# A change to a kernel

A Trainium2 kernel in Tile. Each change is traced through the code before it is run; then its result is given, and at the end why.

## The inputs

From the reference program:

~~~python
D_MODEL = 1024
BATCH = 1
SEQ = 512
DEPTH = 1
MEM_LEN = 256
EPS = 1e-6
GDN_HEADS = 4
GDN_DK = 128
GDN_DV = 128
GDN_CONV = 4
GDN_CHUNK = 64
QK_A = GDN_HEADS * GDN_DK
V_A = GDN_HEADS * GDN_DV
QKV_A = 2 * QK_A + V_A
CONV_CH = 512
CONV_K = 31
XA_HEADS = 4
XA_DH = 128
XA_W = XA_HEADS * XA_DH
N_BRANCH = 3
FFN_DIM = 2816
FFN_CONV = 3
IN_DIM = QKV_A + GDN_HEADS + GDN_HEADS + V_A + 2 * CONV_CH + XA_W + N_BRANCH * D_MODEL
kernel_name = "hybrid_gdn_conformer_xattn_block"
_drawn_inputs = setup_inputs
def setup_inputs(seed: int = 0) -> dict:
    key = jax.random.key(seed)
    ks = jax.random.split(key, 32)
    f32 = jnp.float32
    L = DEPTH
    def nrm(k, shape, fan_in):
        return jax.random.normal(k, shape, f32) * (fan_in ** -0.5)
    def gain(k, shape):
        return 1.0 + 0.02 * jax.random.normal(k, shape, f32)
    def bias(k, shape):
        return 0.02 * jax.random.normal(k, shape, f32)
    dt = jnp.exp(jax.random.uniform(ks[5], (L, GDN_HEADS), f32, math.log(1e-3), math.log(1e-1)))
    return {
        'x': jax.random.normal(ks[0], (BATCH, SEQ, D_MODEL), f32),
        'mem': jax.random.normal(ks[1], (BATCH, MEM_LEN, D_MODEL), f32),
        'norm_mix': gain(ks[2], (L, D_MODEL)),
        'w_in': nrm(ks[3], (L, D_MODEL, IN_DIM), D_MODEL),
        'gdn_conv_w': nrm(ks[4], (L, GDN_CONV, QKV_A), GDN_CONV),
        'gdn_dt_bias': dt + jnp.log(-jnp.expm1(-dt)),
        'gdn_a_log': jnp.log(jax.random.uniform(ks[6], (L, GDN_HEADS), f32, 1.0, 16.0)),
        'gdn_norm': gain(ks[7], (L, GDN_DV)),
        'w_gdn_out': nrm(ks[8], (L, V_A, D_MODEL), V_A),
        'cc_glu_b': bias(ks[9], (L, 2 * CONV_CH)),
        'cc_dw_w': nrm(ks[10], (L, CONV_K, CONV_CH), CONV_K),
        'cc_dw_b': bias(ks[11], (L, CONV_CH)),
        'cc_ln_w': gain(ks[12], (L, CONV_CH)),
        'cc_ln_b': bias(ks[13], (L, CONV_CH)),
        'w_cc_out': nrm(ks[14], (L, CONV_CH, D_MODEL), CONV_CH),
        'mem_norm': gain(ks[15], (L, D_MODEL)),
        'w_mem_kv': nrm(ks[16], (L, D_MODEL, 2 * XA_W), D_MODEL),
        'w_xa_out': nrm(ks[17], (L, XA_W, D_MODEL), XA_W),
        'gate_b': bias(ks[18], (L, N_BRANCH * D_MODEL)),
        'w_o': nrm(ks[19], (L, D_MODEL, D_MODEL), D_MODEL),
        'norm_ffn': gain(ks[20], (L, D_MODEL)),
        'w_up': nrm(ks[21], (L, D_MODEL, 2 * FFN_DIM), D_MODEL),
        'ffn_dw_w': nrm(ks[22], (L, FFN_CONV, FFN_DIM), FFN_CONV),
        'ffn_dw_b': bias(ks[23], (L, FFN_DIM)),
        'w_down': nrm(ks[24], (L, FFN_DIM, D_MODEL), FFN_DIM),
        'norm_final': gain(ks[25], (D_MODEL,)),
    }
def setup_inputs(seed=0):
    import zlib
    import numpy as np
    out = dict(_drawn_inputs(seed))
    spreads = {}
    factors = {'norm_mix': 4.114,
     'gdn_norm': 8.0,
     'cc_glu_b': 32.901,
     'cc_dw_b': 23.786,
     'cc_ln_w': 58.944,
     'cc_ln_b': 64.0,
     'mem_norm': 8.0,
     'gate_b': 8.0,
     'norm_ffn': 13.792,
     'ffn_dw_b': 19.186,
     'norm_final': 7.821}
    for name, (base, spread) in spreads.items():
        noise = np.random.default_rng([zlib.crc32(name.encode()), seed]).standard_normal(out[name].shape)
        drawn = base * np.exp(spread * noise) if base else spread * noise
        out[name] = __import__('jax').numpy.asarray(drawn.astype(out[name].dtype))
    for name, factor in factors.items():
        out[name] = (out[name] * factor).astype(out[name].dtype)
    return out
~~~

## The kernel

This version passes the check below.

~~~python
from collections import deque
from contextlib import ExitStack
import numpy as np
import concourse.bass as bass
import concourse.tile as tile
from concourse import mybir
from concourse._compat import with_exitstack
F32 = mybir.dt.float32
F32R = mybir.dt.float32r
AF = mybir.ActivationFunctionType
ALU = mybir.AluOpType
AX = mybir.AxisListType
P = 128
S = 512
LAG = 2
POOLC = (5, 6)
POOLX = (2, 5)
XQ = 3
XV = 4
KA = 1
PM = 6
PX = 11
PX2 = 2
WARM = 10
NSLOT = 72
D = 1024
KD = D // P
M = 256
H = 4
NT = S // P
F = 2816
NJ = F // P
EPS = 1e-6
SCALE = 128.0 ** -0.5
NEG = -1e30
_VEC = [("nmix", KD), ("nmem", KD), ("gconv", 12 * 4), ("gnorm", 1), ("glub", 8), ("dww", 4 * 31), ("dwb", 4),
        ("lnw", 4), ("lnb", 4), ("gateb", 24), ("nffn", KD), ("fdw", NJ * 3), ("fdb", NJ), ("nfin", KD),
        ("dt", H), ("alog", H), ("wab", KD * 8)]
VOFF, _o = {}, 0
for _n, _w in _VEC:
    VOFF[_n] = (_o, _w)
    _o += _w
NVEC = _o
_CM = [("ident", P), ("cum", P), ("suf", P), ("one", P), ("mid", P), ("neg", P), ("blk", P), ("par", 64), ("sel8", 8), ("sel4", 4), ("fold", 8)]
COFF, _o = {}, 0
for _n, _w in _CM:
    COFF[_n] = (_o, _w)
    _o += _w
NCM = _o
@with_exitstack
def hybrid_kernel(ctx: ExitStack, tc: tile.TileContext, xT, memT, wall, vecs, cms, yT):
    nc = tc.nc
    PS = bass.MemoryType.PSUM
    const = ctx.enter_context(tc.tile_pool(name="const", bufs=1))
    tp = ctx.enter_context(tc.tile_pool(name="tp", bufs=1))
    wraw = ctx.enter_context(tc.tile_pool(name="wraw", bufs=4))
    wsp = ctx.enter_context(tc.tile_pool(name="wsp", bufs=4))
    cp = ctx.enter_context(tc.tile_pool(name="cp", bufs=1))
    dp = ctx.enter_context(tc.tile_pool(name="dp", bufs=1, space=bass.MemoryType.DRAM))
    psm = ctx.enter_context(tc.tile_pool(name="psm", bufs=3, space=PS))
    psg = ctx.enter_context(tc.tile_pool(name="psg", bufs=4, space=PS))
    pss = ctx.enter_context(tc.tile_pool(name="pss", bufs=1, space=PS))
    ctx.enter_context(tc.manual_schedule(engines={mybir.EngineType.PE, mybir.EngineType.SP}))
    uid = [0]
    def nm(p):
        uid[0] += 1
        return f"{p}{uid[0]}"
    slots = deque(range(NSLOT))
    owner = {}
    low = [99]
    def T(shape=(P, S), dt=F32, n="t"):
        i = slots.popleft()
        low[0] = min(low[0], len(slots))
        t = tp.tile(list(shape), dt, name=nm(n), tag=f"slot{i}")
        owner[t.tensor.name] = i
        return t
    def free(*ts):
        for t in ts:
            slots.append(owner.pop(t.tensor.name))
    def C(shape, dt=F32, n="c"):
        return cp.tile(list(shape), dt, name=nm(n))
    def MM():
        return psm.tile([P, S], F32, name=nm("mm"), tag="mm")
    def G(shape=(P, S)):
        return psg.tile(list(shape), F32, name=nm("g"), tag="g")
    def SM(shape):
        return pss.tile(list(shape), F32, name=nm("sm"), tag="sm")
    V, A, G_, PE = nc.vector, nc.scalar, nc.gpsimd, nc.tensor
    def f(t):
        return t.bitcast(F32)
    def sl(t):
        return slice(t * P, (t + 1) * P)
    phases = {}
    def act(ph, out, in_, func, **kw):
        i = A.activation(out, in_, func, **kw)
        for j in phases.get(ph - 1, ()):
            tc.add_manual_dep(i.ins, j.ins.name,
                              mybir.DependencyInfo(mybir.DependencyClass.NoSync, mybir.DependencyReason.DATA),
                              reason="table phase")
        phases.setdefault(ph, []).append(i)
    def MNE(o, i, w):
        V.tensor_scalar(o, i, w, None, op0=ALU.mult)
    def split(src, hi, lo, scale=None, eng=V):
        if scale is None:
            A.copy(hi, src)
            eng.tensor_tensor(lo, src, f(hi), op=ALU.subtract)
        else:
            A.activation(hi, src, AF.Copy, scale=scale)
            V.scalar_tensor_tensor(lo, src, scale, f(hi), op0=ALU.mult, op1=ALU.subtract)
    def run(main, *bgs):
        cnt = [0.0] * len(bgs)
        for _ in main:
            for i, (g, period) in enumerate(bgs):
                cnt[i] += 1
                while cnt[i] >= period:
                    cnt[i] -= period
                    next(g, None)
    def drain(g):
        n = 0
        for _ in g:
            n += 1
        if n: print("drained", n)
    def chain(*gs):
        for g in gs:
            yield from g
    def rr(*gs):
        gs = list(gs)
        while gs:
            for g in list(gs):
                try:
                    next(g)
                    yield
                except StopIteration:
                    gs.remove(g)
    def pause(n):
        for _ in range(n):
            yield
    vec = const.tile([P, NVEC], F32, name="vec")
    cm = const.tile([P, NCM], F32, name="cm")
    mraw = [T((P, 2, M), n="mraw") for _ in range(4)]
    nc.sync.dma_start(vec[:, :2 * KD], vecs[:, :2 * KD])
    def vc(n, i=0, w=1):
        o = VOFF[n][0]
        return vec[:, o + i:o + i + w]
    def cmat(n):
        o, w = COFF[n]
        return cm[:, o:o + w]
    ident = cmat("ident")
    ones = const.tile([P, 1], F32, name="ones")
    V.memset(ones, 1.0)
    mhalf = const.tile([P, 16], F32, name="mhalf")
    G_.memset(mhalf, -0.5)
    warm = T(n="warm")
    V.memset(warm, 1.0)
    act(0, warm[:, :1], ones, AF.Exp)
    ps = G()
    for _ in range(WARM):
        PE.matmul(ps[:, :P], warm[:, P:2 * P], warm[:, :P], start=True, stop=True)
    free(warm)
    chunks = {}
    state = [0]
    AHEAD = 4
    pos = [4 * KD]
    def fetch(upto):
        while state[0] < min(upto, wall.shape[0]):
            c = state[0]
            raw = wraw.tile([P, 8 * P], F32, name=nm("raw"), tag="raw")
            n = 4 * P if c < 2 else 8 * P
            for o in range(0, 8 * P, n):
                nc.sync.dma_start(raw[:, o:o + n], wall[c][:, o:o + n])
            hi = wsp.tile([P, 8 * P], F32R, name=nm("whi"), tag="whi")
            lo = wsp.tile([P, 8 * P], F32R, name=nm("wlo"), tag="wlo")
            for o in range(0, 8 * P, n):
                c_ = slice(o, o + n)
                split(raw[:, c_], hi[:, c_], lo[:, c_], eng=G_ if c in POOLC else V)
            chunks[c] = (hi, lo)
            state[0] += 1
    def wtile(i, n=1):
        fetch(i // 8 + AHEAD)
        hi, lo = chunks[i // 8]
        o = (i % 8) * P
        return hi[:, o:o + n * P], lo[:, o:o + n * P]
    last = [None]
    def proj(ps, xh, xl, at=None):
        n = len(xh)
        for k in range(n):
            hi, lo = wtile(pos[0] if at is None else at + k)
            if at is None:
                pos[0] += 1
            PE.matmul(ps, hi, xh[k], start=(k == 0), stop=False)
            PE.matmul(ps, hi, xl[k], start=False, stop=False)
            last[0] = PE.matmul(ps, lo, xh[k], start=False, stop=(k == n - 1))
            yield
    def paced(ins):
        tc.add_manual_dep(ins.ins, last[0].ins.name,
                          mybir.DependencyInfo(mybir.DependencyClass.NoSync, mybir.DependencyReason.DATA),
                          reason="pace")
    def colsum(ps, sqs, ts):
        for t in ts:
            for i, s in enumerate(sqs):
                PE.matmul(ps[:, t:t + 1], s[:, sl(t)], ones, start=(i == 0), stop=(i == len(sqs) - 1))
    def invroot(dst, src, scale):
        n = dst.shape[1]
        t = C((P, n))
        V.tensor_scalar(t, src, float(scale), EPS, op0=ALU.mult, op1=ALU.add)
        G_.tensor_tensor(dst, t, mhalf[:, :n], op=ALU.pow)
    def bcast(ps, r, nt):
        for t in range(nt):
            PE.matmul(ps[:, sl(t)], r[:, t:t + 1].to_broadcast([P, P]), ident, start=True, stop=True)
    def rows(src, nt, nq, rt):
        hl = C((P, nt, 2 * nq), F32R)
        V.tensor_copy(hl[:, :, :nq], src)
        V.tensor_tensor(hl[:, :, nq:], src, f(hl[:, :, :nq]), op=ALU.subtract)
        yield from pause(1)
        ps = SM((P, S))
        for t in range(nt):
            PE.transpose(ps[:2 * nq, sl(t)], f(hl[:, t]), ident)
        A.copy(rt, ps[:2 * nq, :nt * P])
        yield
    def squares(tiles, add):
        acc = None
        for t in tiles:
            s = T(n="sq")
            A.activation(s, t, AF.Square)
            if acc is not None:
                add.tensor_tensor(s, s, acc, op=ALU.add)
                free(acc)
            acc = s
        return acc
    x = [T(n="x") for _ in range(KD)]
    mn = [T((P, 2, M), n="mn") for _ in range(4)]
    mh = [T((P, 2, M), F32R, n="mh") for _ in range(4)]
    ml = [T((P, 2, M), F32R, n="ml") for _ in range(4)]
    def load_mem(i):
        nc.sync.dma_start(mraw[i], memT[:, 2 * i:2 * i + 2])
        for k in range(2):
            MNE(mn[i][:, k], mraw[i][:, k], vc("nmem", 2 * i + k))
        split(mn[i], mh[i], ml[i])
    load_mem(0)
    fetch(1)
    load_mem(1)
    fetch(2)
    load_mem(2)
    load_mem(3)
    fetch(XV)
    xh = [T(dt=F32R, n="xh") for _ in range(KD)]
    xl = [T(dt=F32R, n="xl") for _ in range(KD)]
    for k in range(KD):
        nc.sync.dma_start(x[k], xT[:, k])
        split(x[k], xh[k], xl[k], vc("nmix", k))
        if k == XQ:
            fetch(5)
    nc.sync.dma_start(cm[:, :P], cms[:, :P])
    fetch(6)
    nc.sync.dma_start(vec[:, 2 * KD:], vecs[:, 2 * KD:])
    nc.sync.dma_start(cm[:, P:], cms[:, P:])
    msq = squares([m.rearrange("p a b -> p (a b)") for m in mraw], G_)
    G_.tensor_tensor(msq[:, :M], msq[:, :M], msq[:, M:], op=ALU.add)
    free(*mraw)
    rm, rx = C((P, 2)), C((P, NT))
    rmb = T((P, M), n="rmb")
    hh, hl = [], []
    def memnorm():
        yield from pause(PM)
        ps = SM((P, 2))
        colsum(ps, [msq], range(2))
        free(msq)
        invroot(rm, ps, 1.0 / D)
        yield from pause(5)
        ps = G((P, M))
        bcast(ps, rm, 2)
        V.tensor_copy(rmb, ps)
        yield
    rxb = T(n="rxb")
    def xnorm():
        xsq = squares(x, V)
        yield from pause(PX)
        ps = SM((P, NT))
        colsum(ps, [xsq], range(NT))
        free(xsq)
        invroot(rx, ps, 1.0 / D)
        yield from pause(PX2)
        ps = G()
        bcast(ps, rx, NT)
        V.tensor_copy(rxb, ps)
        yield
        for k in range(KD):
            t = T(n="h")
            V.scalar_tensor_tensor(t, x[k], vc("nmix", k), rxb, op0=ALU.mult, op1=ALU.mult)
            a, b = T(dt=F32R, n="hh"), T(dt=F32R, n="hl")
            split(t, a, b, eng=G_ if k in POOLX else V)
            free(t, x[k])
            hh.append(a)
            hl.append(b)
            yield
    km = [(T((P, 2, M), F32R, n="kmh"), T((P, 2, M), F32R, n="kml")) for _ in range(2)]
    vm = [(T(dt=F32R, n="vmh"), T(dt=F32R, n="vml")) for _ in range(2)]
    def mem_v():
        vps = [MM(), MM()]
        pos[0] = 4 * KD
        for k in range(KD):
            wh, wl = wtile(4 * k, 4)
            for m in range(2):
                a, b = mh[k // 2][:, k % 2, sl(m)], ml[k // 2][:, k % 2, sl(m)]
                PE.matmul(vps[m], a, wh, start=(k == 0), stop=False)
                PE.matmul(vps[m], a, wl, start=False, stop=False)
                PE.matmul(vps[m], b, wh, start=False, stop=(k == KD - 1))
                yield
        for m in range(2):
            t = T(n="vm")
            A.activation(t, vps[m], AF.Copy, scale=rm[:, m:m + 1])
            split(t, *vm[m], eng=G_)
            free(t)
    def mem_k():
        for h in range(H):
            if h == KA:
                proj_ab()
            ps = MM()
            yield from proj(ps[:, :M], [mh[k // 2][:, k % 2] for k in range(KD)],
                            [ml[k // 2][:, k % 2] for k in range(KD)])
            t = T((P, M), n="km")
            V.tensor_tensor(t, ps[:, :M], rmb, op=ALU.mult)
            split(t, *(a[:, h % 2] for a in km[h // 2]), eng=G_)
            free(t)
        free(rmb, *mn, *mh, *ml)
    wab = [T((P, 4, P), F32R, n="wab") for _ in range(2)]
    for i in range(2):
        wv = vc("wab", 32 * i, 32).rearrange("p (k c) -> p k c", c=8)
        G_.memset(f(wab[i]), 0.0)
        A.copy(wab[i][:, :, :8], wv)
        V.tensor_tensor(wab[i][:, :, 8:16], wv, f(wab[i][:, :, :8]), op=ALU.subtract)
    def C16():
        return C((P, NT, H))
    beta = C16()
    edec = C((P, 3, NT, H))
    eg, ekd, egl = edec[:, 0], edec[:, 1], edec[:, 2]
    dec = [T((P, H, P), n="dec") for _ in range(NT)]
    grow = T((16, S), F32R, n="grow")
    sel8 = const.tile([16, 8], F32R, name="sel8")
    V.tensor_copy(sel8, cmat("sel8")[:16])
    sel4 = const.tile([8, 4], F32R, name="sel4")
    V.tensor_copy(sel4, cmat("sel4")[:8])
    ps_ab = []
    def rep(ap):
        return ap.unsqueeze(1).to_broadcast([P, NT, H])
    def proj_ab():
        ps_ab.append(MM())
        for k in range(KD):
            w = wab[k // 4][:, k % 4]
            PE.matmul(ps_ab[0], w, hh[k], start=(k == 0), stop=False)
            PE.matmul(ps_ab[0], w, hl[k], start=False, stop=(k == KD - 1))
        free(*wab)
    def decay():
        yield from pause(8 * KA)
        abT = T((16, S), n="abT")
        V.tensor_copy(abT, ps_ab[0][:16])
        yield from pause(2)
        ps = SM((P, NT, 8))
        for t in range(NT):
            PE.matmul(ps[:, t], abT[:, sl(t)], cmat("fold")[:16], start=True, stop=True)
        free(abT)
        sa, sb, sc, sd = C16(), C16(), C16(), C16()
        ab = C((P, NT, 8))
        V.tensor_copy(ab, ps)
        ealog = C((P, H))
        act(0, ealog, vc("alog", 0, H), AF.Exp)
        V.tensor_tensor(sa, ab[:, :, :H], rep(vc("dt", 0, H)), op=ALU.add)
        V.scalar_tensor_tensor(sb, sa, -1.0, sa, op0=ALU.mult, op1=ALU.max)
        act(0, sb, sb, AF.Exp, scale=-1.0)
        V.tensor_scalar(sc, sb, 1.0, None, op0=ALU.add)
        V.scalar_tensor_tensor(sb, sc, -1.0, sb, op0=ALU.add, op1=ALU.subtract)
        V.reciprocal(sd, sc)
        V.tensor_tensor(sb, sb, sd, op=ALU.mult)
        act(0, sc, sc, AF.Ln)
        V.tensor_tensor(sc, sc, sb, op=ALU.subtract)
        V.scalar_tensor_tensor(sa, sa, 0.0, sc, op0=ALU.max, op1=ALU.add)
        V.scalar_tensor_tensor(sa, sa, -1.0, rep(ealog), op0=ALU.mult, op1=ALU.mult)
        act(0, beta, ab[:, :, H:], AF.Exp, scale=-1.0)
        V.tensor_scalar(beta, beta, 1.0, None, op0=ALU.add)
        V.reciprocal(beta, beta)
        yield from pause(8)
        ps = SM((P, 4, NT, H))
        for i, n in enumerate(("cum", "suf", "one", "mid")):
            PE.matmul(ps[:, i], cmat(n), sa, start=True, stop=True)
        act(0, edec, ps[:, :3], AF.Exp)
        mg = C((P, NT, 8))
        V.tensor_copy(mg[:, :, :H], ps[:, 3])
        V.tensor_copy(mg[:, :, H:], eg)
        yield from pause(3)
        yield from rows(mg, NT, 8, grow)
        yield from pause(2)
        for h in range(H):
            ps = G()
            PE.matmul(ps, sel8[:, h:h + 1].to_broadcast([16, P]), grow, start=True, stop=True)
            for t in range(NT):
                V.scalar_tensor_tensor(dec[t][:, h], ps[:, sl(t)], mg[:, t, h:h + 1], cmat("neg"),
                                       op0=ALU.subtract, op1=ALU.add)
            yield
        for t in range(NT):
            act(0, dec[t], dec[t], AF.Exp)
    och, ocl = [None] * H, [None] * H
    pps = []
    def scores(hp):
        for t in range(NT):
            ps = G((P, 2, M))
            for i in range(2):
                qh, ql = qc[2 * hp + i]
                kh, kl = km[hp]
                PE.matmul(ps[:, i], qh[:, sl(t)], kh[:, i], start=True, stop=False)
                PE.matmul(ps[:, i], qh[:, sl(t)], kl[:, i], start=False, stop=False)
                PE.matmul(ps[:, i], ql[:, sl(t)], kh[:, i], start=False, stop=True)
            nmx = C((P, 2))
            V.tensor_reduce(nmx, ps, axis=AX.X, op=ALU.max)
            V.tensor_scalar(nmx, nmx, -SCALE, None, op0=ALU.mult)
            e, z = T((P, 2, M), n="e"), C((P, 2))
            for i in range(2):
                act(0, e[:, i], ps[:, i], AF.Exp, scale=SCALE, bias=nmx[:, i:i + 1], accum_out=z[:, i:i + 1])
            V.reciprocal(z, z)
            for i in range(2):
                V.tensor_scalar(e[:, i], e[:, i], z[:, i:i + 1], None, op0=ALU.mult)
            pps.append(e)
            yield
        free(*km[hp], *qc[2 * hp], *qc[2 * hp + 1])
    def mixmem(hp):
        for i in range(2):
            h = 2 * hp + i
            pT = [(T(dt=F32R, n="pTh"), T(dt=F32R, n="pTl")) for _ in range(2)]
            for m in range(2):
                ps = G()
                for t in range(NT):
                    PE.transpose(ps[:, sl(t)], pps[hp * NT + t][:, i, sl(m)], ident)
                split(ps, *pT[m])
                yield
            yield
            ps = G()
            for m in range(2):
                (vh, vl), (ph, pl) = vm[m], pT[m]
                PE.matmul(ps, vh[:, sl(h)], ph, start=(m == 0), stop=False)
                PE.matmul(ps, vh[:, sl(h)], pl, start=False, stop=False)
                PE.matmul(ps, vl[:, sl(h)], ph, start=False, stop=(m == 1))
            och[h], ocl[h] = T(dt=F32R, n="och"), T(dt=F32R, n="ocl")
            split(ps, och[h], ocl[h])
            for a in pT:
                free(*a)
            yield
        free(*pps[hp * NT:(hp + 1) * NT])
        if hp:
            for a in vm:
                free(*a)
    qc = []
    def proj_qc():
        for h in range(H):
            ps = MM()
            yield from proj(ps, xh, xl)
            t = T(n="qc")
            V.tensor_tensor(t, ps, rxb, op=ALU.mult)
            qh, ql = T(dt=F32R, n="qch"), T(dt=F32R, n="qcl")
            split(t, qh, ql, eng=G_)
            free(t)
            qc.append((qh, ql))
        free(*xh, *xl)
    gm, gx = memnorm(), xnorm()
    next(gx)
    run(mem_v(), (gm, 1), (gx, 1))
    run(proj_qc(), (gx, 1))
    drain(gx)
    free(rxb)
    gd = decay()
    run(mem_k(), (gd, 1))
    u, cc = [], []
    def proj_glu(part):
        for c in range(4):
            ps = MM()
            yield from proj(ps, hh, hl)
            t = T(n="u")
            if part == 0:
                A.activation(t, ps, AF.Identity, bias=vc("glub", c))
                u.append(t)
            else:
                act(1, t, ps, AF.Sigmoid, bias=vc("glub", 4 + c))
                V.tensor_tensor(u[c], u[c], t, op=ALU.mult)
                free(t)
    def conv31():
        for c in range(4):
            a = T(n="cc")
            cc.append(a)
            V.tensor_scalar(a, u[c], vc("dww", c * 31 + 30), vc("dwb", c), op0=ALU.mult, op1=ALU.add)
            yield
            for s in range(1, 31):
                paced(V.scalar_tensor_tensor(a[:, s:], u[c][:, :S - s], vc("dww", c * 31 + 30 - s), a[:, s:],
                                             op0=ALU.mult, op1=ALU.add))
                yield
            free(u[c])
    ga = chain(gd, scores(0), scores(1), mixmem(0), mixmem(1))
    run(proj_glu(0), (ga, 1))
    drain(ga)
    run(proj_glu(1))
    def proj_conv(dst, c0):
        for c in range(c0, c0 + 4):
            ps = MM()
            yield from proj(ps, hh, hl)
            t = T(n="qkv")
            A.activation(t, ps, AF.Copy, scale=vc("gconv", c * 4 + 3))
            for s in range(1, 4):
                V.scalar_tensor_tensor(t[:, s:], ps[:, :S - s], vc("gconv", c * 4 + 3 - s), t[:, s:],
                                       op0=ALU.mult, op1=ALU.add)
            act(2, t, t, AF.Silu)
            dst.append(t)
    sz = []
    def proj_z():
        for h in range(H):
            ps = MM()
            yield from proj(ps, hh, hl)
            t = T(n="sz")
            act(2, t, ps, AF.Silu)
            sz.append(t)
    q, k_, v = [], [], []
    rq, rk = C16(), C16()
    kbc, kgc, kdc = C16(), C16(), C16()
    at = [T((P, H, P), n="at") for _ in range(NT)]
    qkm = []
    NB = P // 32
    d_in = dp.tile([NT * H * NB, 32 * P + 32], F32, name="d_in")
    d_out = dp.tile([NT * H * NB, 32, 2, 32], F32, name="d_out")
    tc32 = C((P, NT * H, 2, 32))
    def cb(c16, t):
        return c16[:, t].unsqueeze(2).to_broadcast([P, H, P])
    def l2(r, src):
        ps = SM((P, NT, H))
        for h in range(H):
            s = T(n="sq")
            A.activation(s, src[h], AF.Square)
            for t in range(NT):
                PE.matmul(ps[:, t, h:h + 1], s[:, sl(t)], ones, start=True, stop=True)
            free(s)
            yield
        invroot(r.rearrange("p t h -> p (t h)"), ps.rearrange("p t h -> p (t h)"), 1.0)
    def gdn_k():
        yield from l2(rk, k_)
        V.tensor_tensor(kbc, beta, rk, op=ALU.mult)
        V.tensor_tensor(kgc, kbc, eg, op=ALU.mult)
        V.tensor_tensor(kdc, ekd, rk, op=ALU.mult)
        yield from pause(6)
        krow = T((8, S), F32R, n="krow")
        yield from rows(kbc, NT, H, krow)
        yield from pause(2)
        kb = []
        for h in range(H):
            ps = G()
            PE.matmul(ps, sel4[:, h:h + 1].to_broadcast([8, P]), krow, start=True, stop=True)
            t = T(n="kb")
            V.tensor_tensor(t, k_[h], ps, op=ALU.mult)
            kb.append(t)
            yield
        free(krow)
        wr = d_in.rearrange("(t b) x -> t (b x)", t=NT * H)[:, :P * P].rearrange("t (p i) -> p t i", p=P)
        for t in range(NT):
            G_.tensor_tensor(dec[t], dec[t], cb(rk, t), op=ALU.mult)
            ps = G((P, H, P))
            for h in range(H):
                PE.matmul(ps[:, h], k_[h][:, sl(t)], kb[h][:, sl(t)], start=True, stop=True)
            V.tensor_tensor(at[t], ps, dec[t], op=ALU.mult)
            A.dma_start(wr[:, t * H:(t + 1) * H], at[t])
            yield
        free(*kb)
    def gdn_q():
        yield from l2(rq, q)
        for t in range(NT):
            ps = G((P, H, P))
            for h in range(H):
                PE.matmul(ps[:, h], k_[h][:, sl(t)], q[h][:, sl(t)], start=True, stop=True)
            o = T((P, H, P), n="qkm")
            V.tensor_tensor(o, ps, dec[t], op=ALU.mult)
            free(dec[t])
            qkm.append(o)
            yield
        for h in range(H):
            ps = G()
            PE.matmul(ps, sel8[:, H + h:H + h + 1].to_broadcast([16, P]), grow, start=True, stop=True)
            V.tensor_tensor(q[h], q[h], ps, op=ALU.mult)
            yield
        free(grow)
    def base_inverse():
        n = NT * H * NB
        blk = [T((n, 16, 32), n="blk") for _ in range(2)]
        ti = [T((n, 32, 16), n="ti") for _ in range(2)]
        rd = d_in[:, :32 * P].rearrange("q (j i) -> q j i", j=32)
        for a in range(2):
            A.dma_start(blk[a], rd[:, 16 * a:16 * a + 16, :32])
            G_.memset(ti[a], 0.0)
            G_.memset(ti[a].rearrange("p i c -> p (i c)")[:, 256 * a:256 * a + 256:17], 1.0)
        yield from pause(4)
        tmp = [T((n, S), n="tmp") for _ in range(2)]
        for j in range(31):
            for a, eng in enumerate((G_, V)):
                w, m = min(j + 1 - 16 * a, 16), 31 - j
                if w <= 0:
                    continue
                t = tmp[a][:, :m * w].rearrange("p (i c) -> p i c", c=w)
                eng.tensor_tensor(t, blk[j // 16][:, j % 16, j + 1:].unsqueeze(2).to_broadcast([n, m, w]),
                                  ti[a][:, j, :w].unsqueeze(1).to_broadcast([n, m, w]), op=ALU.mult)
                d = ti[a][:, j + 1:, :w]
                eng.tensor_tensor(d, d, t, op=ALU.subtract)
        free(*tmp, *blk)
        tit = [T((n, 16, 32), n="tit") for _ in range(2)]
        for a in (1, 0):
            V.tensor_copy(tit[a], ti[a].rearrange("p i c -> p c i"))
            A.dma_start(d_out[:, :, 0, 16 * a:16 * a + 16], ti[a])
            A.dma_start(d_out[:, 16 * a:16 * a + 16, 1], tit[a])
        free(*ti, *tit)
        A.dma_start(tc32.rearrange("p t a c -> p t (a c)"),
                    d_out.rearrange("(t b) i a c -> (b i) t (a c)", b=NB))
        yield
    tts, kds, kgs, vbs = [None] * NT, [None] * NT, [None] * NT, [None] * NT
    osq, oz = [], []
    st = [None]
    blkm = cmat("blk").rearrange("p (b c) -> p b c", c=32)
    parm = cmat("par").rearrange("p (b c) -> p b c", c=32)
    def invert(t):
        tc_ = tc32[:, t * H:(t + 1) * H]
        tm, tt_ = T((P, H, 64), n="tm"), T((P, H, P), n="tt")
        tts[t] = tt_
        G_.tensor_tensor(tm.rearrange("p h (b c) -> p h b c", c=32),
                         tc_[:, :, 0].unsqueeze(2).to_broadcast([P, H, 2, 32]),
                         parm.unsqueeze(1).to_broadcast([P, H, 2, 32]), op=ALU.mult)
        G_.tensor_tensor(tt_.rearrange("p h (b c) -> p h b c", c=32),
                         tc_[:, :, 1].unsqueeze(2).to_broadcast([P, H, NB, 32]),
                         blkm.unsqueeze(1).to_broadcast([P, H, NB, 32]), op=ALU.mult)
        lo = [slice(64 * p, 64 * p + 32) for p in range(2)]
        up = [slice(64 * p + 32, 64 * p + 64) for p in range(2)]
        ps = G((P, H, 32))
        for h in range(H):
            for a, b in zip(lo, up):
                PE.matmul(ps[b, h], at[t][a, h, b], tc_[a, h, 0], start=True, stop=True)
        m1 = T((P, H, 32), n="m1")
        for b in up:
            A.copy(m1[b], ps[b])
        yield
        px, py = G((P, H, 32)), G((P, H, 32))
        for h in range(H):
            for a, b in zip(lo, up):
                PE.matmul(px[b, h], tc_[b, h, 1], m1[b, h], start=True, stop=True)
                PE.matmul(py[a, h], m1[b, h], tc_[b, h, 1], start=True, stop=True)
        for a, b in zip(lo, up):
            V.tensor_scalar(tm[b, :, :32], px[b], -1.0, None, op0=ALU.mult)
            A.activation(tt_[a, :, b], py[a], AF.Copy, scale=-1.0)
        free(m1)
        yield
        a, b = slice(0, 64), slice(64, P)
        ps = G((P, H, 64))
        for h in range(H):
            PE.matmul(ps[b, h], at[t][a, h, b], tm[a, h], start=True, stop=True)
        m1 = T((P, H, 64), n="m1")
        A.copy(m1[b], ps[b])
        yield
        ps = G((P, H, 64))
        for h in range(H):
            PE.matmul(ps[a, h], m1[b, h], tt_[b, h, b], start=True, stop=True)
        V.tensor_scalar(tt_[a, :, b], ps[a], -1.0, None, op0=ALU.mult)
        free(tm, at[t], m1)
        yield
    def prep(t):
        ps = G((P, H, P))
        for h in range(H):
            PE.transpose(ps[:, h], k_[h][:, sl(t)], ident)
        if t < NT - 1:
            kds[t] = T((P, H, P), n="kd")
            V.tensor_tensor(kds[t], ps, cb(kdc, t), op=ALU.mult)
        if t:
            kgs[t] = T((P, H, P), n="kg")
            V.tensor_tensor(kgs[t], ps, cb(kgc, t), op=ALU.mult)
        yield
        ps = G((P, H, P))
        for h in range(H):
            PE.transpose(ps[:, h], v[h][:, sl(t)], ident)
        vbs[t] = T((P, H, P), n="vb")
        V.tensor_tensor(vbs[t], ps, cb(beta, t), op=ALU.mult)
        if t == NT - 1:
            free(*k_, *v)
        yield
    def scan(t):
        if t:
            ps = G((P, H, P))
            for h in range(H):
                PE.matmul(ps[:, h], kgs[t][:, h], tts[t][:, h], start=True, stop=True)
            nw = T((P, H, P), n="nw")
            A.activation(nw, ps, AF.Copy, scale=-1.0)
            free(kgs[t])
            yield
        ps = G((P, H, P))
        for h in range(H):
            PE.matmul(ps[:, h], tts[t][:, h], vbs[t][:, h], start=True, stop=(t == 0))
            if t:
                PE.matmul(ps[:, h], nw[:, h], st[0][:, h], start=False, stop=True)
        vn = T((P, H, P), n="vn")
        A.copy(vn, ps)
        free(tts[t], vbs[t])
        if t:
            free(nw)
        yield
        yield
        if t < NT - 1:
            ps = G((P, H, P))
            for h in range(H):
                PE.matmul(ps[:, h], kds[t][:, h], vn[:, h], start=True, stop=True)
            free(kds[t])
            sn = T((P, H, P), n="st")
            if t == 0:
                V.tensor_copy(sn, ps)
            else:
                for h in range(H):
                    V.scalar_tensor_tensor(sn[:, h], st[0][:, h], egl[:, t, h:h + 1], ps[:, h],
                                           op0=ALU.mult, op1=ALU.add)
            yield
        ps = G((P, H, P))
        for h in range(H):
            if t:
                PE.matmul(ps[:, h], st[0][:, h], q[h][:, sl(t)], start=True, stop=False)
            PE.matmul(ps[:, h], vn[:, h], qkm[t][:, h], start=(t == 0), stop=True)
        s = T((P, H, P), n="sq")
        A.activation(s, ps, AF.Square)
        osq.append(s)
        for h in range(H):
            if t == 0:
                oz.append(T(n="oz"))
            V.tensor_tensor(oz[h][:, sl(t)], ps[:, h], sz[h][:, sl(t)], op=ALU.mult)
        free(vn, qkm[t])
        if t:
            free(st[0])
        if t < NT - 1:
            st[0] = sn
        else:
            free(*q, *sz)
        yield
    oah, oal = [], []
    def out_norm():
        ps = SM((P, NT, H))
        for t in range(NT):
            for h in range(H):
                PE.matmul(ps[:, t, h:h + 1], osq[t][:, h], ones, start=True, stop=True)
            free(osq[t])
            if t % 2 == 0:
                yield
        rqs, ro = C16(), C16()
        V.tensor_scalar(rqs, rq, SCALE, None, op0=ALU.mult)
        V.tensor_tensor(ro, ps, rqs, op=ALU.mult)
        V.tensor_tensor(ro, ro, rqs, op=ALU.mult)
        rof = ro.rearrange("p t h -> p (t h)")
        invroot(rof, rof, 1.0 / P)
        V.tensor_tensor(ro, ro, rqs, op=ALU.mult)
        yield from pause(5)
        orow = T((8, S), F32R, n="orow")
        yield from rows(ro, NT, H, orow)
        yield from pause(2)
        for h in range(H):
            ps = G()
            PE.matmul(ps, sel4[:, h:h + 1].to_broadcast([8, P]), orow, start=True, stop=True)
            V.scalar_tensor_tensor(oz[h], oz[h], vc("gnorm"), ps, op0=ALU.mult, op1=ALU.mult)
            a, b = T(dt=F32R, n="oah"), T(dt=F32R, n="oal")
            split(oz[h], a, b)
            free(oz[h])
            oah.append(a)
            oal.append(b)
            yield
        free(orow)
    gc = conv31()
    run(proj_conv(k_, 4), (gc, 3))
    gk = gdn_k()
    run(proj_conv(q, 0), (gk, 1.3), (gc, 4))
    gq = chain(gk, base_inverse(), gdn_q())
    run(proj_conv(v, 8), (gq, 1), (gc, 4))
    gp = chain(gq, prep(0), prep(1))
    run(proj_z(), (chain(pause(8), gp), 2), (gc, 1.5))
    gi = chain(gp, pause(8), rr(invert(0), invert(1)), rr(invert(2), invert(3), chain(scan(0), prep(2), prep(3))),
               scan(1), pause(1), scan(2), pause(1), scan(3), pause(1), out_norm())
    mg_ = [None] * KD
    def branch(br, yh, yl, add):
        sgs = []
        for o in range(KD + LAG):
            if o < KD:
                ps = MM()
                yield from proj(ps, hh, hl)
                sg = T(n="sg")
                act(3, sg, ps, AF.Sigmoid, bias=vc("gateb", br * KD + o))
                sgs.append(sg)
            o -= LAG
            if o >= 0:
                if not yh:
                    raise RuntimeError("branch input")
                sg = sgs[o]
                ps = MM()
                yield from proj(ps, yh, yl)
                V.tensor_tensor(sg, sg, ps, op=ALU.mult)
                if mg_[o] is None:
                    mg_[o] = sg
                else:
                    add.tensor_tensor(mg_[o], mg_[o], sg, op=ALU.add)
                    free(sg)
        free(*yh, *yl)
    run(branch(2, och, ocl, G_), (gi, 1.6), (gc, 1.3))
    uh, ul = [], []
    def addup(ts):
        s = T(n="s")
        V.tensor_tensor(s, ts[0], ts[1], op=ALU.add)
        for t in ts[2:]:
            V.tensor_tensor(s, s, t, op=ALU.add)
        return s
    def lnorm():
        s = addup(cc)
        yield from pause(6)
        ps = SM((P, NT))
        colsum(ps, [s], range(NT))
        free(s)
        mu = C((P, NT))
        V.tensor_scalar(mu, ps, 1.0 / 512, None, op0=ALU.mult)
        yield from pause(2)
        ps = G()
        bcast(ps, mu, NT)
        for c in range(4):
            V.tensor_tensor(cc[c], cc[c], ps, op=ALU.subtract)
        s = squares(cc, V)
        yield from pause(10)
        ps = SM((P, NT))
        colsum(ps, [s], range(NT))
        free(s)
        rl = C((P, NT))
        invroot(rl, ps, 1.0 / 512)
        yield from pause(4)
        ps = G()
        bcast(ps, rl, NT)
        for c in range(4):
            V.tensor_tensor(cc[c], cc[c], ps, op=ALU.mult)
            sg = T(n="sg")
            act(3, sg, cc[c], AF.Sigmoid, scale=vc("lnw", c), bias=vc("lnb", c))
            A.activation(cc[c], cc[c], AF.Identity, scale=vc("lnw", c), bias=vc("lnb", c))
            V.tensor_tensor(cc[c], cc[c], sg, op=ALU.mult)
            a, b = T(dt=F32R, n="uh"), T(dt=F32R, n="ul")
            split(cc[c], a, b)
            free(cc[c], sg)
            uh.append(a)
            ul.append(b)
        yield
    gl = chain(gc, pause(30), lnorm())
    run(branch(0, oah, oal, G_), (gi, 1), (gl, 1))
    run(branch(1, uh, ul, V), (gl, 1))
    drain(gl)
    free(*hh, *hl)
    mgh, mgl = [], []
    for o in range(KD):
        a, b = T(dt=F32R, n="mgh"), T(dt=F32R, n="mgl")
        split(mg_[o], a, b)
        free(mg_[o])
        mgh.append(a)
        mgl.append(b)
    fh, fl, x1 = [], [], []
    fsq = [None]
    def proj_o():
        for o in range(KD):
            t = T(n="x1")
            nc.sync.dma_start(t, xT[:, o])
            ps = MM()
            yield from proj(ps, mgh, mgl)
            V.tensor_tensor(t, t, ps, op=ALU.add)
            x1.append(t)
            a, b = T(dt=F32R, n="fh"), T(dt=F32R, n="fl")
            split(t, a, b, vc("nffn", o))
            fh.append(a)
            fl.append(b)
            s = T(n="sq")
            A.activation(s, t, AF.Square)
            if o == 0:
                fsq[0] = s
            else:
                V.tensor_tensor(fsq[0], fsq[0], s, op=ALU.add)
                free(s)
    run(proj_o())
    free(*mgh, *mgl)
    rf = C((P, NT))
    rfb = T(n="rfb")
    def fnorm():
        yield from pause(5)
        ps = SM((P, NT))
        colsum(ps, fsq, range(NT))
        free(*fsq)
        invroot(rf, ps, 1.0 / D)
        yield from pause(5)
        ps = G()
        bcast(ps, rf, NT)
        V.tensor_copy(rfb, ps)
        yield
    ah, al = [], []
    def ffn_up():
        for j in range(NJ):
            ps = MM()
            yield from proj(ps, fh, fl)
            pv = G()
            gv = proj(pv, fh, fl)
            for _ in range(8 if j == 0 else 1):
                next(gv)
                yield
            g = T(n="fg")
            V.tensor_tensor(g, ps, rfb, op=ALU.mult)
            c = T(n="fc")
            A.activation(c, g, AF.Identity, scale=vc("fdw", 3 * j + 2), bias=vc("fdb", j))
            for s in (1, 2):
                V.scalar_tensor_tensor(c[:, s:], g[:, :S - s], vc("fdw", 3 * j + 2 - s), c[:, s:],
                                       op0=ALU.mult, op1=ALU.add)
            act(4, c, c, AF.Silu)
            free(g)
            G_.tensor_tensor(c, c, rfb, op=ALU.mult)
            yield from gv
            V.tensor_tensor(c, c, pv, op=ALU.mult)
            if j == NJ - 1:
                free(*fh, *fl)
            a, b = T(dt=F32R, n="ah"), T(dt=F32R, n="al")
            split(c, a, b)
            free(c)
            ah.append(a)
            al.append(b)
    gf = fnorm()
    run(ffn_up(), (gf, 1))
    nsq = [None, None]
    HS = S // 2
    def ffn_down():
        for o in range(KD - 1):
            ps = MM()
            yield from proj(ps, ah, al)
            V.tensor_tensor(x1[o], x1[o], ps, op=ALU.add)
            s = T(n="sq")
            A.activation(s, x1[o], AF.Square)
            if o == 0:
                nsq[0] = s
            else:
                V.tensor_tensor(nsq[0], nsq[0], s, op=ALU.add)
                free(s)
            A.activation(x1[o], x1[o], AF.Copy, scale=vc("nfin", o))
    rn = C((P, NT))
    def final_norm(t0, t1):
        c, n = slice(t0 * P, t1 * P), t1 - t0
        ps = SM((P, NT))
        colsum(ps, nsq, range(t0, t1))
        invroot(rn[:, t0:t1], ps[:, t0:t1], 1.0 / D)
        yield from pause(4)
        ps = G((P, n * P))
        bcast(ps, rn[:, t0:t1], n)
        w = 4 // n
        for o in range(0, KD, w):
            y = T((P, w, n * P), n="y")
            for k in range(w):
                if o + k == KD - 1:
                    V.scalar_tensor_tensor(y[:, k], x1[o + k][:, c], vc("nfin", o + k), ps, op0=ALU.mult, op1=ALU.mult)
                else:
                    V.tensor_tensor(y[:, k], x1[o + k][:, c], ps, op=ALU.mult)
            (nc.sync if o // w % 2 else A).dma_start(yT[o:o + w, :, c].rearrange("o p c -> p o c"), y)
        yield
    nsq[1] = T(n="sq")
    def last_tile(t0, t1):
        c, n = slice(t0 * P, t1 * P), (t1 - t0) * P
        ps = MM()
        yield from proj(ps[:, :n], [t[:, c] for t in ah], [t[:, c] for t in al], at=pos[0])
        V.tensor_tensor(x1[KD - 1][:, c], x1[KD - 1][:, c], ps[:, :n], op=ALU.add)
        A.activation(nsq[1][:, c], x1[KD - 1][:, c], AF.Square)
    run(ffn_down())
    run(last_tile(0, 2))
    run(last_tile(2, 4), (chain(pause(4), final_norm(0, 2)), 1))
    drain(final_norm(2, 4))
    print('low', low)
def _tiles(w):
    k, n = w.shape
    return w.reshape(k // P, P, n // P, P).transpose(2, 0, 1, 3).reshape(-1, P, P)
def _cols(v):
    return np.asarray(v).reshape(-1, P).T
def _layout(i):
    g = {n: np.asarray(a) for n, a in i.items()}
    w = g["w_in"][0]
    ab, z, glu, qc, gate = 1536, 1544, 2056, 3080, 3592
    kv = g["w_mem_kv"][0]
    parts = [kv[:, 512:].reshape(KD, P, 4, P).transpose(0, 2, 1, 3).reshape(-1, P, P)]
    parts += [_tiles(w[:, qc:qc + 512]), _tiles(kv[:, :512]), _tiles(w[:, glu:glu + 1024]), _tiles(w[:, 512:1024]),
              _tiles(w[:, :512]), _tiles(w[:, 1024:1536])]
    def mixed(br, wo):
        a = _tiles(w[:, gate + br * D:gate + (br + 1) * D]).reshape(KD, 8, P, P)
        b = _tiles(wo).reshape(KD, 4, P, P)
        seq = []
        for o in range(KD + LAG):
            seq += ([a[o]] if o < KD else []) + ([b[o - LAG]] if o >= LAG else [])
        return np.concatenate(seq)
    parts.append(_tiles(w[:, z:z + 512]))
    parts.append(mixed(2, g["w_xa_out"][0]))
    parts.append(mixed(0, g["w_gdn_out"][0]))
    parts.append(mixed(1, g["w_cc_out"][0]))
    parts.append(_tiles(g["w_o"][0]))
    up = g["w_up"][0]
    a = np.stack([_tiles(up[:, :F]).reshape(NJ, 8, P, P), _tiles(up[:, F:]).reshape(NJ, 8, P, P)], 1)
    parts.append(a.reshape(-1, P, P))
    parts.append(_tiles(g["w_down"][0]))
    wall = np.concatenate(parts)
    wall = wall.reshape(-1, 8, P, P).transpose(0, 2, 1, 3).reshape(-1, P, 8 * P)
    cw = g["gdn_conv_w"][0]
    dw = g["cc_dw_w"][0]
    fw = g["ffn_dw_w"][0]
    def taps(c):
        k, n = c.shape
        return c.reshape(k, n // P, P).transpose(2, 1, 0).reshape(P, -1)
    vec = {"nmix": _cols(g["norm_mix"][0]), "nmem": _cols(g["mem_norm"][0]), "gconv": taps(cw),
           "gnorm": _cols(g["gdn_norm"][0]), "glub": _cols(g["cc_glu_b"][0]), "dww": taps(dw),
           "dwb": _cols(g["cc_dw_b"][0]), "lnw": _cols(g["cc_ln_w"][0]), "lnb": _cols(g["cc_ln_b"][0]),
           "gateb": _cols(g["gate_b"][0]), "nffn": _cols(g["norm_ffn"][0]), "fdw": taps(fw),
           "fdb": _cols(g["ffn_dw_b"][0]), "nfin": _cols(g["norm_final"]),
           "dt": np.broadcast_to(g["gdn_dt_bias"][0], (P, H)), "alog": np.broadcast_to(g["gdn_a_log"][0], (P, H)),
           "wab": w[:, ab:ab + 8].reshape(KD, P, 8).transpose(1, 0, 2).reshape(P, -1)}
    vecs = np.concatenate([vec[n] for n, _ in _VEC], 1)
    r = np.arange(P)
    row, col = r[:, None], r[None, :]
    def sel(n):
        return (row % n == np.arange(n)[None, :]).astype(np.float32)
    c = {"ident": np.eye(P), "cum": row <= col, "suf": row > col, "one": np.ones((P, P)),
         "mid": ((row >= 64) & (row <= col)).astype(np.float32) - ((row < 64) & (row > col)),
         "neg": np.where(col >= row, 0.0, NEG), "blk": row // 32 == col // 32,
         "par": row // 32 % 2 == np.arange(64)[None, :] // 32, "sel8": sel(8), "sel4": sel(4), "fold": sel(8)}
    cms = np.concatenate([np.asarray(c[n], np.float32) for n, _ in _CM], 1)
    xT = g["x"][0].T.reshape(KD, P, S).transpose(1, 0, 2)
    memT = g["mem"][0].T.reshape(KD, P, M).transpose(1, 0, 2)
    return {"xT": xT, "memT": memT, "wall": wall, "vecs": vecs, "cms": cms}
_INS = ["xT", "memT", "wall", "vecs", "cms"]
def kernel(**inputs):
    import concourse.bacc as _bacc
    from concourse.bass_utils import run_bass_kernel_spmd as _run
    nc = _bacc.Bacc("TRN2", target_bir_lowering=False, num_devices=1)
    lay = _layout(inputs)
    arrays, args = {}, []
    for name in _INS:
        a = np.ascontiguousarray(lay[name])
        arrays[name] = a
        args.append(nc.dram_tensor(name, a.shape, mybir.dt.from_np(a.dtype), kind="ExternalInput").ap())
    args.append(nc.dram_tensor("yT", (KD, P, S), F32, kind="ExternalOutput").ap())
    with tile.TileContext(nc, schedule_with_timeline_sim=True) as tc:
        hybrid_kernel(tc, *args)
    r = _run(nc, [arrays], core_ids=[0])
    y = r.results[0]["yT"]
    return np.ascontiguousarray(y.reshape(D, S).T).reshape(1, S, D)
~~~

## The check

Each version is built for the chip and then run in the instruction-level simulator with its race detector on. The run must end, and the outputs must be finite and agree with the reference within bounds. A version can fail by a data race, a semaphore race, a deadlock, NaN or inf, wrong values, a read of memory that it has not written, or a refusal by the build. The simulator fills memory that was never written with NaN and refuses most reads of bytes that still belong to an earlier tile. Tile gives a tile its slot at its first write; tiles of one tag take their slots in the order in which the code first writes them, while other ready work may be reordered; a deadlock over slots is found when the kernel is built.

## Change 1, to the kernel above

~~~diff
--- before.py
+++ after.py
@@ -18,9 +18,9 @@
 XQ = 3
 XV = 4
 KA = 1
-PM = 6
-PX = 11
-PX2 = 2
+PM = 10
+PX = 24
+PX2 = 3
 WARM = 10
 NSLOT = 72
 D = 1024
~~~

### Trace

1. The diff has one hunk, three constants. `PM` goes from 6 to 10: the pause in `memnorm()` before `colsum` into an `SM` tile (tag "sm"), which gates `rm` and `rmb`. `PX` goes from 11 to 24: the pause in `xnorm()` before `colsum` and `rx`. `PX2` goes from 2 to 3: the pause before `bcast` and `V.tensor_copy(rxb, ps)`. No shape or index changes; the point in the traced program where these writers, and what their generators trace after them, appear moves.

2. How the generators interleave. `run` does `for _ in main:` and, with period 1, one `next(g, None)` per main yield. `mem_v()` yields once per (k, m), so 8*2 = 16 times. `proj` yields 8 times per head, so `proj_qc()` yields 32 times. Before these, `next(gx)` is called once alone.

3. `PM`: is `rm` written before `A.activation(t, vps[m], AF.Copy, scale=rm[:, m:m + 1])`? Calls 1 to 10 of `gm` return from the pause. Call 11 runs `colsum`, `free(msq)` and `invroot(rm, ps, 1.0 / D)`, then yields the first of `pause(5)`; calls 11 to 15 are those five. Call 16 runs `bcast(ps, rm, 2)` and `V.tensor_copy(rmb, ps)`. The readers of `rm` sit after the 16th yield of `mem_v`, on its 17th advance, so `rm` precedes them.

4. `gm` gets no drain later, so is `rmb` written at all? Call 16 is the last call available, and it is exactly the one that writes `rmb`. The margin is zero, but `mem_k` reads `rmb` afterwards, so the write comes first. `PM` = 11 would have missed it; 10 does not.

5. `PX` in the `mem_v` run. The lone `next(gx)` is call 1: it traces `squares(x, V)` and returns the first of 24 pauses. The 16 yields of `mem_v` give calls 2 to 17. With 11 and 2, call 12 was the `colsum` and call 14 wrote `rxb`, both inside this run. With 24, call 17 is still a pause, so nothing of `rx` or `rxb` is traced when `mem_v` ends.

6. `PX` in the `proj_qc` run. Main yields 1 to 8 are k = 0 to 7 of head 0, giving `gx` calls 18 to 25. Calls 18 to 24 finish the pauses. Call 25 traces `colsum(ps, [xsq], range(NT))`, `free(xsq)` and `invroot(rx, ps, 1.0 / D)`, and yields the first of `pause(3)`. Calls 26 and 27 are the other two. Call 28 traces `bcast(ps, rx, NT)` and `V.tensor_copy(rxb, ps)`.

7. Where is `rxb` first read? On the 9th advance of `proj_qc`, head 0's `proj` ends and `V.tensor_tensor(t, ps, rxb, op=ALU.mult)` is traced, then head 1's k = 0 yields. That lies between `gx` calls 25 and 26. The write comes at call 28, three calls later. Heads 1, 2 and 3 read after calls 33, 41 and 49, all after the write; only head 0 is early.

8. Could another write fill those bytes or order the read? `rxb = T(n="rxb")` only takes a slot number. Counting the deque: mraw 0-3, warm 4, x 5-12, mn 13-16, mh 17-20, ml 21-24, xh 25-32, xl 33-40, squares 41-44, rmb 45, rxb 46. Slot 46 has no earlier tile. The only writer of `rxb` is the copy in `xnorm`. Dependencies follow traced accesses, so a read traced earlier becomes a predecessor of the later copy, not its consumer. Nothing supplies data to head 0's read.

9. Remaining places. The single "sm" bank is used by `memnorm` at call 11 and `xnorm` at call 25, in order. After call 28, the eight `hh`/`hl` steps fall in calls 28 to 36 or so, well below 49, and `drain(gx)` follows, so `mem_k` and `proj_ab` find their inputs. Holding `xsq` and `x` longer costs few of the 72 slots.

10. The weighing: `PM` just fits; `PX` with `PX2` places the first read of `rxb` ahead of its only write, fixed by the trace on every schedule. NaN in `qc[0]` would be a consequence, but the read of an unwritten tile is met first. The forecast is a read of memory never written.

Verdict before the run: it reads memory that it has not written, or goes out of bounds (chance of passing: 3 in 100).

### Result

The version read memory that it had not written, or went out of bounds.

~~~text
RuntimeError: Attempt to read data for sbuf tensor rxb68_248 (id: 76) accessed memory that's uninitialized
~~~

## Trying a fix

Step 7 found this fault: rxb68_248 in the message is the tile rxb, read for head 0 after gx call 25 but written at call 28. PX + PX2 + 1 must be at most 25, so PX becomes 21 while PX2 stays 3.

~~~diff
--- before.py
+++ after.py
@@ -20,5 +20,5 @@
 KA = 1
 PM = 10
-PX = 24
+PX = 21
 PX2 = 3
 WARM = 10
~~~

The colsum for rx moves to call 22 and the copy into rxb to call 25, just before head 0 reads it. All eight hh and hl pairs exist by call 33 of 49, so proj_ab finds them. PM = 10 still writes rmb at call 16. Live slots peak at about 70 of 72. The margin is zero calls but fixed by the code; the altered timing is the remaining risk. Chance of passing: 93 in 100.

The patched version passed the check.

The run confirms that `PX = 21` brings the copy into `rxb` before head 0's read; the patched version was not run on a chip. It cures the fault and adds no order beyond that need. It gives up 3 of the 13 pauses that the change added to `PX`. Tracing head 0's multiply later in `proj_qc` would be another place to mend. The slot peak in the forecast is not shown here.

## Why change 1 failed

The rule is in the code: generator order is trace order, and a read traced before the only write cannot depend on it. Before the change the constants 11 and 2 protected these lines: the copy fell on call 14, inside the `mem_v` run, ahead of every projection of `proj_qc`.

A chip would be harmed too (not run): head 0's query would be scaled by whatever bytes SBUF held.

The trace in hindsight. The forecast was right, by the right cause. Steps 6 and 7 decided it. Step 8's slot count holds, and so does step 4's count for `PM`.

Step 9 is loose by one call: "the eight `hh`/`hl` steps fall in calls 28 to 36 or so". Call 28 yields right after the copy, so the eight steps fall in calls 29 to 36. Its "costs few of the 72 slots" was not counted. `PM = 10` and `PX2 = 3` stand in the patched version, which passed.

To carry over. When a change lengthens the pauses of a generator that runs beside another, count its calls up to the one that traces the write, and compare that with the advance on which the main generator first traces the read.
